# A change to a kernel

A Trainium2 kernel in raw Bass. Each change is traced through the code before it is run; then its result is given, and at the end why.

## The inputs

From the reference program:

~~~python
D_MODEL = 1024
BATCH = 1
SEQ = 256
DEPTH = 2
CHUNK = 64
HEAD_DIM = 128
MIX_WIDTH = D_MODEL
RET_WIDTH = MIX_WIDTH // 2
SB_WIDTH = MIX_WIDTH - RET_WIDTH
N_RET_HEADS = RET_WIDTH // HEAD_DIM
N_SB_HEADS = SB_WIDTH // HEAD_DIM
D_FF = ((8 * D_MODEL // 3 + 255) // 256) * 256
SB_BLOCK = 128
ROPE_BASE = 10000.0
EPS = 1e-6
IN_WIDTHS = (RET_WIDTH, RET_WIDTH, RET_WIDTH, RET_WIDTH, SB_WIDTH, SB_WIDTH, SB_WIDTH)
IN_WIDTH = sum(IN_WIDTHS)
IN_SPLITS = tuple(int(c) for c in np.cumsum(IN_WIDTHS)[:-1])
GRID_W = 64
CTX_LEN = 256
N_MOD = 9
D_FF_2 = int(math.ceil(8 * D_MODEL / 3 / 128)) * 128
FFN_RES = 0.5
NEG_INF = -1e30
A_WIDTH = D_MODEL // 4
A_HEADS = 4
A_HEAD_DIM = A_WIDTH // A_HEADS
CHUNK_2 = 128
B_WIDTH = D_MODEL // 2
B_HEADS = 4
B_V_DIM = B_WIDTH // B_HEADS
B_QK_DIM = B_V_DIM // 2
C_WIDTH = D_MODEL // 4
C_HEAD_DIM = 64
C_HEADS = C_WIDTH // C_HEAD_DIM
C_KV_HEADS = 2
C_GROUP = C_HEADS // C_KV_HEADS
WINDOW = 128
BLK = 128
W_UV_A = 2 * A_WIDTH
def setup_inputs(seed=0):
    out = dict(first_inputs(seed))
    for name, value in second_inputs(seed + 1).items():
        if name != "x":
            out[name + "_2"] = value
    return out
def setup_inputs(seed=0):
    import zlib
    import numpy as np
    out = dict(_drawn_inputs(seed))
    spreads = {}
    factors = {'ret_norm_g': 5.776,
     'sb_norm_g': 3.325,
     'norm2_g': 3.087,
     'final_g': 2.813,
     'norm_pre_2': 4.546,
     'norm_post_2': 5.186,
     'gmlp_v_gain_2': 25.357,
     'gmlp_b_s_2': 73.425,
     'diff_subln_2': 200.0,
     'swa_sink_2': 8.0}
    for name, (base, spread) in spreads.items():
        noise = np.random.default_rng([zlib.crc32(name.encode()), seed]).standard_normal(out[name].shape)
        drawn = base * np.exp(spread * noise) if base else spread * noise
        out[name] = __import__('jax').numpy.asarray(drawn.astype(out[name].dtype))
    for name, factor in factors.items():
        out[name] = (out[name] * factor).astype(out[name].dtype)
    return out
~~~

## The kernel

This version passes the check below. Parts that the changes do not touch are left out, as marked.

~~~python
from collections import Counter
from contextlib import ExitStack
import math
import concourse.bass as bass
from concourse import mybir
F32 = mybir.dt.float32
F32R = mybir.dt.float32r
ALU = mybir.AluOpType
ACT = mybir.ActivationFunctionType
AX_X = mybir.AxisListType.X
P = 128
D = 1024
# ... lines 13 to 18 left out
RING = 4
UNIT = 1024
CH = 512
# ... lines 22 to 25 left out
MOD_CHUNKS = N_MOD * D // CH
# ... lines 27 to 35 left out
LEAD, TRAIL = 0, 1
def across(s, c=1):
    return s["kind"] == "ffn" and s["tw"] == 4 and c > 0
def pair_banks(q):
    return ((0, 1), (6, 7), (4, 5))[q % 3]
def by_tile(s, g):
    return s["tt"] == 4 and g == len(s["groups"]) - 1
# ... lines 43 to 48 left out
def plan():
    subs = []
    for l in range(DEPTH):
        subs.append(dict(kind="ret", blk=1, l=l, tw=2, tt=2, chunks=WIN1_CHUNKS, k=KD))
        subs.append(dict(kind="ffn", blk=1, l=l, tw=2, tt=2, chunks=GU_CHUNKS, k=KF))
    for l in range(DEPTH):
        last = l == DEPTH - 1
        subs.append(dict(kind="ffn", blk=2, l=l, j=0, tw=4, tt=4, chunks=GU_CHUNKS, k=KF))
        subs.append(dict(kind="mix", blk=2, l=l, j=1, tw=4, tt=2 if last else 4, chunks=WIN2_CHUNKS, k=KD))
        t = 2 if last else 4
        subs.append(dict(kind="ffn", blk=2, l=l, j=2, tw=t, tt=t, chunks=GU_CHUNKS, k=KF))
    unit = silu = a = xs = f = f_act = pairs = 0
    for i, s in enumerate(subs):
# ... lines 62 to 67 left out
        if s["kind"] == "ret":
            s["cols"] = [c0 // CH for c0 in (SQ, SK, RQ, RK, SV, RV, RG)]
# ... lines 70 to 74 left out
        s["u_tall"] = unit
        unit += s["k"]
        sizes = [4, 4, 2, 4, 4, 4] if s["k"] == KF else [4, 4]
        s["groups"] = [list(range(sum(sizes[:g]), sum(sizes[:g + 1]))) for g in range(len(sizes))]
        s["silu0"], s["pair0"] = silu, pairs
        silu += s["tw"] * (1 if across(s) else s["chunks"]) * (s["kind"] == "ffn")
        pairs += 2 * (s["chunks"] - 1) * across(s)
        s["a0"] = a
        a += 2 * s["k"]
        s["xs0"], s["f0"], s["f_act0"] = [], [], []
        for st in (LEAD, TRAIL):
# ... lines 86 to 89 left out
            f += 4 if s["tw"] == 4 else (2 if s["blk"] == 1 else 1)
            f_act += 4 if s["tw"] == 4 else (0 if s["blk"] == 1 else 1)
    return subs, unit
SUBS, N_UNITS = plan()
def progress():
    done, taken, share = {}, {}, {}
    count = tiles = 0
    for s in SUBS:
# ... lines 98 to 108 left out
        number = s["a0"]
        for group in s["groups"]:
            for st in (LEAD, TRAIL):
                for k in group:
                    count += 1
                    done[s["u_tall"] + k, st] = count
                    share[s["u_tall"] + k, st] = number
                    number += 1
    return done, taken, share
DONE, TAKEN, SHARE = progress()
def mod_plan():
    groups, pieces, sum_at, cols_at = [], [], {}, {}
    def host(g, units, summed, ctx=True):
        pieces.extend(units)
        sum_at[summed] = cols_at[summed + 4] = len(groups)
        groups.append((g, ctx))
    def lead_passes(s, first, each):
        return [u for u, count in zip(first, each) for _ in range(count)]
    for i, g in ((1, 0), (3, 1)):
# ... lines 128 to 146 stand in the diff
        out += [s["u_wide"] + 4 * c + u for c in s["cols"] for u in range(4)]
        out += [s["u_tall"] + k for k in s["rows"]]
    return out
WEIGHTS = weight_units()
STICK_FIRST = (4, 5, 6, 7, 0, 1, 2, 3)
SPLIT_BEFORE = 2
def jobs_of(s):
    tiles = (2, 3, 0, 1) if s["tt"] == 4 else (0, 1)
    out = [("B", hg, t) for hg in range(4) for t in tiles]
    for there in ([(2, 3), (0, 1)] if s["tt"] == 4 else [(0, 1)]):
        out += [("C", hg, t) for hg in (4, 5) for t in there]
    return out
STEPS = [{2: {5: [0], 6: [1], 7: [2]},
          3: {i: [3 + i] for i in range(8)},
# ... lines 161 to 169 left out
def steps_left(s):
    return range(max(max(v) for v in STEPS[s["l"]][4].values()) + 1, LAST_STEP[s["l"]] + 1)
# ... lines 172 to 177 left out
def build(nc, a, out):
    ctx = ExitStack()
    with ctx:
        cursor = [max(nc.sbuf_base + 31, 16512) // 32 * 32]
        places = {}
        def at(name, shape, dt, offset):
            return nc.alloc_sbuf_tensor_at(name, shape, dt, offset=offset)
        def region(name, size):
            places[name] = cursor[0]
            cursor[0] += (size + 31) // 32 * 32
            assert cursor[0] <= nc.sbuf_usable_end, (name, cursor[0])
            return places[name]
        def sb(name, shape, dt=F32):
            return at(name, shape, dt, region(name, 4 * math.prod(shape[1:])))
        raw = sb("raw", [P, RING, UNIT])
        whi = sb("whi", [P, RING, UNIT], F32R)
        wlo = sb("wlo", [P, RING, UNIT], F32R)
        x = sb("x", [P, 4, D])
        ahi = sb("ahi", [P, 1024], F32R)
        alo = sb("alo", [P, 1024], F32R)
        rows = sb("rows", [P, 4, D])
        r_m = region("m", 16384)
        mraw = at("mraw", [P, 4, 2, CH], F32, r_m)
        macc = at("macc", [P, 2, 4, CH], F32, places["rows"])
        macc_r = at("macc_r", [P, 1, 4, CH], F32, places["x"] + 8192)
        prob = at("prob", [P, 2, 2, 512], F32, r_m)
        vsq = at("vsq", [P, 4, 256], F32, r_m + 8192)
        ws = at("ws", [P, 4, P], F32, r_m + 12288)
        wmask = at("wmask", [P, 2, 256], F32, r_m + 14336)
        r_x = region("xs", 32768)
        xhi = at("xhi", [P, KD, 512], F32R, r_x)
        xlo = at("xlo", [P, KD, 512], F32R, r_x + 16384)
        xhi1 = at("xhi1", [P, KD, 256], F32R, r_x)
        xlo1 = at("xlo1", [P, KD, 256], F32R, r_x + 8192)
        es = at("es", [P, 4, 384], F32, r_x + 16384)
        wts = at("wts", [P, 4, 384], F32, r_x + 22528)
        qkT = at("qkT", [P, 2, 512], F32, r_x + 28672)
        zs = at("zs", [P, 4, 384], F32, places["rows"] + 8192)
        mixT2 = at("mixT2", [P, KD, 512], F32, r_x)
        kThi = at("kThi", [P, 2, 512], F32R, places["ahi"])
        kTlo = at("kTlo", [P, 2, 512], F32R, places["alo"])
# ... lines 219 to 250 left out
        mrow = sb("mrow", [P, CH])
# ... lines 252 to 257 left out
        lamw = at("lamw", [P, DEPTH, 4, 64], F32, places["rows"] + 12288)
        lprod = at("lprod", [P, DEPTH, 2, 64], F32, places["rows"] + 8192)
# ... lines 260 to 278 left out
        ps = ctx.enter_context(nc.psum_tensor("ps", [P, 8 * BANK], F32))
        def bank(b, lo=0, hi=BANK):
            return ps[:, BANK * b + lo:BANK * b + hi]
        def sem(name):
            return ctx.enter_context(nc.semaphore(name))
# ... lines 284 to 289 left out
        raw_landed = [sem(f"raw_landed{i}") for i in range(RING)]
# ... lines 291 to 296 left out
        a_split = sem("a_split")
        w_split = sem("w_split")
        unit_done = sem("unit_done")
        mod_added = sem("mod_added")
        mod_summed = sem("mod_summed")
        gate_ready = sem("gate_ready")
# ... lines 303 to 305 left out
        mod_taken = sem("mod_taken")
# ... lines 307 to 352 left out
        g_copied = sem("g_copied")
        gelu_done = sem("gelu_done")
        max_ready = sem("max_ready")
        exp_ready = sem("exp_ready")
        prob_ready = sem("prob_ready")
        wT_ready = sem("wT_ready")
        wT_copied = sem("wT_copied")
        mix_ready = sem("mix_ready")
        mixT_dve = sem("mixT_dve")
        mixT_act = sem("mixT_act")
        gains = nc.dram_tensor("gains", (2, D), F32).ap()
        n_small, n_late, n_block2 = 3, 4, 4
        LATE_AT = {6: ("cs1", cs1), 8: ("tri", tri), 9: ("future", future), 12: ("rmask", rmask)}
        BLOCK2_AT = {20: ("bmod", bmod), 22: ("cs2", cs2), 23: ("post", post), 24: ("bcol", bcol)}
        CTX_AT = SUBS[3]["u_wide"] + 16
        block = ctx.enter_context(nc.Block())
        def accumulator(q):
            return macc_r if GROUPS[q][0] == 8 else macc
        def c_n1(l):
            return l
        def c_n2(l):
            return 2 + l
        def c_mix1(l):
            return 4 + l
        C_FINAL = 6
        def c_pre(l, j):
            return 7 + 3 * l + j
        def c_post(l, j):
            return 3 * l + j
        def rows_wanted(s):
            if s["blk"] == 2:
                return s["tt"] // 2
            return int(s["kind"] == "ffn" and s["l"] == DEPTH - 1)
        def wide_bank(s, c, st, i):
            if not wide_tiles(s, c, 1 - st):
# ... lines 388 to 400 left out
        for s in SUBS[:-1]:
            count += {"ffn": 0, "ret": 2, "mix": 2 + s["tt"] // 2}[s["kind"]]
            for st in (LEAD, TRAIL):
                count += len(s["tall"][st]) if s["blk"] == 2 else 2 * (s["i"] == 2 * DEPTH - 1 and st == TRAIL)
                count += len(SUBS[s["i"] + 1]["wide"][st])
                RSTD_AT[s["i"] + 1, st] = count
        def taken_at(s, c0, st=TRAIL):
            return LEAD4 + TAKEN[s["i"], s["cols"].index(c0 // CH), st]
        def operand(s):
            return (xhi1, xlo1) if s["blk"] == 1 else (xhi, xlo)
# ... lines 411 to 413 left out
        for s in SUBS:
# ... lines 415 to 421 left out
                    X_AT["final", t] = count
        X_LAST = [X_AT[len(SUBS) - 1, t] for t in (0, 1)]
        @block.sync
        def _(sp):
            def load_main(u, slot, first=False):
                if not first:
                    sp.wait_ge(w_split, u - RING + 1)
                sp.dma_start(raw[:, slot, :], a["w"][WEIGHTS[u]]).then_inc(raw_landed[slot], 16)
            def load_mod(p):
                if p >= 4:
                    sp.wait_ge(mod_added, p - 3)
                k, half = p % (2 * KD) // 2, p % 2
                c0 = 4 * GROUPS[p // (2 * KD)][0] + 2 * half
                chunks = a["w_mod"].rearrange("(c u) p n -> c u p n", u=4)[c0:c0 + 2, k // 2]
# ... lines 436 to 447 stand in the diff
                sp.dma_start(dst[tuple([slice(None)] * len(dst.shape))], src).then_inc(sem_, 16)
            def load_x(t):
                sp.dma_start(x[:, t, :], a["x"][0, P * t:P * t + P, :]).then_inc(x_landed[t], 16)
            load_main(0, 0, first=True)
            load_x(0)
            constant("ident", ident, ident_landed)
            constant("cols", cols, cols_landed)
            load_main(1, 1, first=True)
            load_x(1)
            load_main(2, 2, first=True)
            load_main(3, 3, first=True)
            for name, dst in (("cT", cT), ("lam", lamw), ("sink", sink)):
                constant(name, dst, small_landed, name != "cT")
            for u in range(RING, N_UNITS):
                load_main(u, u % RING)
                if u in LATE_AT:
                    name, dst = LATE_AT[u]
                    constant(name, dst, late_landed)
                if u in BLOCK2_AT:
# ... lines 467 to 473 stand in the diff
                load_mods(u)
                if u == SUBS[2 * DEPTH]["u_wide"]:
                    sp.wait_ge(a_split, SUBS[2 * DEPTH - 2]["a0"] + 1)
                    constant("vgain", vgain, vgain_landed, True)
            for t in range(2):
                sp.wait_ge(x_ready, X_LAST[t])
                sp.dma_start(out[0, P * t:P * t + P, :], x[:, t, :]).then_inc(out_landed, 16)
            sp.wait_ge(out_landed, 32)
        @block.tensor
        def _(pe):
            n = Counter()
            pe.sem_inc(hT_done, LEAD4)
            def mm(o, lhsT, rhs, start, stop):
                return nc.tensor.matmul(o, lhsT, rhs, start=start, stop=stop, skip_group_check=True)
            def before_the_end(s):
                return 2 if s["blk"] == 1 else 3
            def transposes_in(s, st, which=(0, 1)):
                tiles = s["wide"][st]
                nt = len(tiles)
                if s["blk"] == 2 and 0 in which:
                    n["xn"] += nt
                for i, t in enumerate(tiles):
                    if i not in which:
                        continue
                    if s["blk"] == 2:
# ... lines 499 to 503 left out
                    source = rows if s["blk"] == 2 else x
# ... lines 505 to 510 left out
            def mod_sum(q):
                parts = 2 if GROUPS[q][1] else 1
                pe.wait_ge(mod_added, 2 * KD * (q + 1))
# ... lines 514 to 519 left out
                last.then_inc(mod_summed, 1)
            def mod_columns(g):
                pe.wait_ge(mod_rows, g + 1)
                if g:
                    pe.wait_ge(mod_taken, g)
# ... lines 525 to 527 left out
            def modulation(u):
                if u in SUM_AT:
                    mod_sum(SUM_AT[u])
                if u in COLS_AT:
                    mod_columns(COLS_AT[u])
# ... lines 533 to 541 left out
            def wide_pass(s, c, st):
                tiles = wide_tiles(s, c, st)
                nt = len(s["wide"][st])
                for u in range(4 if tiles else 0):
                    unit = s["u_wide"] + 4 * c + u
                    slot = unit % RING
# ... lines 548 to 550 left out
                    first = c == 0 or not wide_tiles(s, c - 1, st)
                    if first:
# ... lines 553 to 566 left out
                    for kk in range(2):
# ... lines 568 to 574 left out
                        hi, lo = (w[:, slot, CH * kk:CH * kk + CH] for w in (whi, wlo))
# ... lines 576 to 580 left out
                    if first:
# ... lines 582 to 587 left out
                    for k in (2 * u, 2 * u + 1):
                        hi = whi[:, slot, CH * (k % 2):CH * (k % 2) + CH]
# ... lines 590 to 595 left out
                    if u == 1 and s["kind"] == "ffn":
# ... lines 597 to 604 left out
            def across_pass(s, c):
                for u in range(4):
                    unit = s["u_wide"] + 4 * c + u
                    slot = unit % RING
                    pe.wait_ge(w_split, unit + 1)
                    for kk in range(2):
                        k = 2 * u + kk
                        for pair in range(2):
# ... lines 613 to 619 left out
                            for part, b in enumerate(pair_banks(q)):
                                c0 = CH * kk + 256 * part + P * pair
# ... lines 622 to 631 left out
            def wide(s):
                for c in range(s["chunks"]):
                    if across(s, c):
                        across_pass(s, c)
                        continue
# ... lines 637 to 640 left out
            def tall_pass(s, nxt, g, st):
                tiles = s["tall"][st]
                w = P * len(tiles)
                group = s["groups"][g]
                if g == 0:
# ... lines 646 to 648 left out
                    pe.wait_ge(mod_taken, sum(u < s["u_tall"] for u in COLS_AT))
# ... lines 650 to 656 left out
                turns = [(k, (0, 1)[:len(tiles)]) for k in group]
                if by_tile(s, g):
                    turns = [(k, (i,)) for i in range(2) for k in group]
                for k, which in turns:
# ... lines 661 to 674 left out
                    unit = s["u_tall"] + k
                    slot, aslot = unit % RING, (SHARE[unit, st] - s["a0"]) % slots(s)
# ... lines 677 to 679 left out
                    for i in which:
                        ah = ahi[:, w * aslot + P * i:w * aslot + P * i + P]
                        for h in range(2):
                            hi, lo = (v[:, slot, CH * h:CH * h + CH] for v in (whi, wlo))
# ... lines 684 to 686 left out
                    pe.wait_ge(a_split, SHARE[unit, st] + 1)
                    for i in which:
                        al = alo[:, w * aslot + P * i:w * aslot + P * i + P]
                        for h in range(2):
                            last = mm(bank(tall_bank(st, i) + h), al, whi[:, slot, CH * h:CH * h + CH], False, final)
# ... lines 692 to 697 left out
                    if g == 0 and st == LEAD and s["kind"] == "ffn" and not across(s) and k == (0 if len(tiles) == 2 else 1):
                        gate_transposes(s, s["chunks"] - 1, TRAIL)
            def tall(s, nxt):
                for g in range(len(s["groups"])):
                    for st in (LEAD, TRAIL):
                        if s["kind"] == "mix" and s["tt"] == 4 and g == 0 and st == LEAD:
                            continue
                        tall_pass(s, nxt, g, st)
            def lead_units(s, i, group):
                for k in group:
                    unit = s["u_tall"] + k
                    slot, aslot = unit % RING, (SHARE[unit, LEAD] - s["a0"]) % slots(s)
                    pe.wait_ge(w_split, unit + 1)
                    pe.wait_ge(a_split, SHARE[unit, LEAD] + 1)
                    ah, al = (v[:, 256 * aslot + P * i:256 * aslot + P * i + P] for v in (ahi, alo))
                    for h in range(2):
                        hi, lo = (v[:, slot, CH * h:CH * h + CH] for v in (whi, wlo))
# ... lines 715 to 720 left out
            def attention1(s, c, slot):
# ... lines 722 to 760 left out
                def values(i):
                    if i < 4:
                        pe.wait_ge(chunk_taken, taken_at(s, SV))
                        pe.wait_ge(w_ready, 4 * l + i + 1)
                        c0 = SV + P * i
                    else:
                        pe.wait_ge(chunk_taken, taken_at(s, RV))
                        pe.wait_ge(z_taken, 8 * l + i + 1)
                        c0 = RV + P * (i - 4)
                    if i % 4 < 2:
                        pe.wait_ge(qkT_copied, 8 * l + i + 3)
                    else:
                        pe.wait_ge(o_copied, 8 * l + i - 1)
                    w, b = wts[:, i % 4, :], (2, 7)[i % 2]
                    mm(bank(b, 0, P), w[:, 0:P], proj1[:, 0, c0:c0 + P], True, True)
                    mm(bank(b, P, 2 * P), w[:, P:2 * P], proj1[:, 0, c0:c0 + P], True, False)
                    mm(bank(b, P, 2 * P), w[:, 2 * P:3 * P], proj1[:, 1, c0:c0 + P], False, True).then_inc(v_ready, 1)
                if c in (2, 6):
                    p0 = 0 if c == 2 else 4
                    if slot < 4:
                        transposes(p0 + slot)
                    if 1 <= slot < 5:
                        scores(p0 + slot - 1)
# ... lines 784 to 787 left out
                if c == 5 and 1 <= slot < 5:
                    values(slot - 1)
                if c == 6:
                    if slot in (5, 6):
                        mix_transposes1(s, (slot - 3,), (1, 5)[slot - 5])
                    if slot >= 4:
                        values(slot)
# ... lines 795 to 833 left out
            def step2(s, j):
# ... lines 835 to 873 left out
                def values(i):
                    kind, hg, t = jobs[i]
                    pe.wait_ge(wT_copied, jj + i + 1)
                    if i:
                        pe.wait_ge(o_copied, HEADS * DEPTH + jj + i)
                    pe.wait_ge(qkT_copied, HEADS * DEPTH + 6 * l + turned_before(l, j))
                    tiles = (0, 1, 2, 3) if t < 2 else (2, 3)
                    for m, (c0, width) in enumerate([(VB + P * hg, P)] if kind == "B" else [(VC, 64), (VC + 64, 64)]):
                        pe.wait_ge(chunk_taken, taken_at(s, c0))
                        for k, kt in enumerate(tiles):
                            last = mm(bank(7, 64 * m, 64 * m + width), wT[:, i % 2, m, P * k:P * k + P],
                                      proj2[:, kt, c0:c0 + width], k == 0, k == len(tiles) - 1)
                    last.then_inc(v_ready, 1)
# ... lines 887 to 890 left out
                if 0 <= j - 3 < len(jobs):
                    values(j - 3)
# ... lines 893 to 942 left out
            for s in SUBS:
# ... lines 944 to 946 left out
                tall(s, SUBS[s["i"] + 1] if s["i"] + 1 < len(SUBS) else None)
# ... lines 948 to 954 left out
        def _(act):
# ... lines 956 to 961 left out
            def split_hi(u):
                slot = u % RING
                if u >= RING:
                    act.wait_ge(unit_done, DONE[u - RING, TRAIL])
                act.wait_ge(raw_landed[slot], 16 * (u // RING + 1))
                nc.scalar.copy(whi[:, slot, :], raw[:, slot, :]).then_inc(hi_done, 1)
            def share_hi(s, k, st):
                src = hid if s["kind"] == "ffn" else (mixT1 if s["kind"] == "ret" else mixT2)
                tiles = s["tall"][st]
                w, number = P * len(tiles), SHARE[s["u_tall"] + k, st]
                before = number - slots(s)
                if before >= s["a0"]:
                    act.wait_ge(unit_done, PASS_OF[before])
                aslot = (number - s["a0"]) % slots(s)
# ... lines 976 to 979 left out
            def operand_hi(s, st, trail=None):
# ... lines 981 to 984 left out
                if s["blk"] == 2:
                    act.wait_ge(cols_ready, 2 + s["i"] - 2 * DEPTH)
                if nt == 2:
# ... lines 988 to 1018 left out
                    if trail:
                        t = trail["tall"][TRAIL][0]
                        n["first"] += 1
                        act.wait_ge(rstd_first, n["first"])
# ... lines 1023 to 1030 left out
                if s["blk"] == 2:
# ... lines 1032 to 1054 left out
            def square_tile(s, st, i):
# ... lines 1056 to 1060 left out
                else:
                    act.wait_ge(unit_done, DONE[s["u_tall"] + s["k"] - 1, st])
                for h in range(2):
                    if h:
                        act.wait_ge(z_halves, 2 * n["z"] + 1)
                    nc.scalar.activation(squares[:, t, CH * h:CH * h + CH], bank(tall_bank(st, i) + h), ACT.Square,
# ... lines 1067 to 1071 left out
            def turn(s, nxt, st):
# ... lines 1073 to 1082 left out
                if s is not None and s["blk"] == 2:
# ... lines 1084 to 1116 left out
            def silus(s, c, st):
                tiles = wide_tiles(s, c, st)
                act.wait_ge(unit_done, DONE[s["u_wide"] + 4 * c + 3, st])
                for i in range(len(tiles)):
# ... lines 1121 to 1123 left out
                    if s["blk"] == 1:
# ... lines 1125 to 1145 left out
            def wide_across(s):
                for c in range(1, s["chunks"]):
# ... lines 1148 to 1151 left out
                    for u in range(4):
# ... lines 1153 to 1155 left out
                        if last:
                            share_hi(s, s["groups"][0][u], LEAD)
                            split_hi(s["u_tall"] + u)
                        else:
                            split_hi(s["u_wide"] + 4 * c + 4 + u)
            def proj_out(s, c, st):
# ... lines 1162 to 1165 left out
                for i, t in enumerate(tiles):
                    src = bank(wide_bank(s, c, st, i))
                    c0 = CH * s["cols"][c]
                    if s["kind"] == "mix" and c0 == UV and not gelu_later(s, st):
                        nc.scalar.activation(dst[:, t, c0:c0 + CH], src, ACT.Gelu_apprx_tanh).then_inc(chunk_taken, 1)
                    elif s["kind"] == "mix":
                        nc.scalar.copy(dst[:, t, c0:c0 + CH], src).then_inc(chunk_taken, 1)
                    else:
                        act.wait_ge(rstd_ready, RSTD_AT[s["i"], st])
                        nc.scalar.activation(dst[:, t, c0:c0 + CH], src, ACT.Silu if c0 == RG else ACT.Copy,
# ... lines 1176 to 1178 left out
            def gelu(s):
                for t in (0, 1):
                    act.wait_ge(chunk_taken, all_taken(s))
                    nc.scalar.activation(proj2[:, t, UV:UV + CH], proj2[:, t, UV:UV + CH],
# ... lines 1183 to 1206 left out
            def wide(s):
# ... lines 1208 to 1210 left out
                ffn = s["kind"] == "ffn"
                for c in range(1 if across(s) else s["chunks"]):
                    if c and ffn:
# ... lines 1214 to 1219 left out
                    if ffn:
# ... lines 1221 to 1226 left out
                    if not following and ffn:
                        act.wait_ge(chunk_taken, LEAD4 + TAKEN[s["i"], c - 1, TRAIL])
                        for k in s["groups"][0][:2]:
                            share_hi(s, k, LEAD)
                            split_hi(s["u_tall"] + k)
                    if ffn:
# ... lines 1233 to 1235 left out
                    if not following and ffn:
                        for k in s["groups"][0][2:]:
                            share_hi(s, k, LEAD)
                            split_hi(s["u_tall"] + k)
                if across(s):
                    wide_across(s)
                elif ffn:
                    silus(s, s["chunks"] - 1, TRAIL)
                    hidden_out(s, s["chunks"] - 1, TRAIL)
            def tall(s):
                for g, group in enumerate(s["groups"]):
                    for st in (LEAD, TRAIL):
                        if s["kind"] == "ffn" and g == 0 and st == LEAD:
                            act.wait_ge(chunk_taken, all_taken(s))
                            continue
                        if s["kind"] != "ffn" and g == 0:
                            continue
                        if by_tile(s, g) and st == TRAIL:
                            square_tile(s, LEAD, 0)
                            for k in group[:3]:
                                share_hi(s, k, TRAIL)
                            square_x(s["tall"][LEAD][0], X_AT[s["i"], s["tall"][LEAD][0]])
                            share_hi(s, group[3], TRAIL)
                            continue
                        for k in group:
                            share_hi(s, k, st)
                            if st == LEAD and not (g == 0 and k < SPLIT_BEFORE):
                                split_hi(s["u_tall"] + k)
            def attention1(s, c):
# ... lines 1265 to 1307 left out
                if c == 7:
                    units = [s["u_tall"] + k for k in range(4)]
# ... lines 1310 to 1346 left out
            def heads_turned(s, j):
                l = s["l"]
                if j in TURNED[l]:
                    hg = TURNED[l][j]
                    if hg == 0:
                        act.wait_ge(x_ready, X_AT[s["i"] - 1, SUBS[s["i"] - 1]["tall"][TRAIL][-1]])
# ... lines 1353 to 1445 left out
            for st in (LEAD, TRAIL):
                turn(None, SUBS[0], st)
# ... lines 1448 to 1451 left out
            for i, s in enumerate(SUBS):
# ... lines 1453 to 1458 left out
                for st in (LEAD, TRAIL):
                    if i + 1 < len(SUBS):
                        turn(s, SUBS[i + 1], st)
# ... lines 1462 to 1464 left out
        def _(dve):
# ... lines 1466 to 1470 left out
            def split_lo(u):
                slot = u % RING
# ... lines 1473 to 1475 left out
                modulation(u - RING - 1)
                if u >= SUBS[2 * DEPTH]["u_wide"]:
                    mod_pieces(u)
            def mod_pieces(u):
                for p, after in enumerate(PIECE_UNIT):
                    if after == u:
                        mod_piece(p)
            def mod_piece(p):
# ... lines 1484 to 1486 left out
                if k:
                    dve.wait_ge(mod_added, p - 1)
                elif q:
                    dve.wait_ge(mod_summed, q)
                for i in range(2 if GROUPS[q][1] else 1):
# ... lines 1492 to 1496 left out
                last.then_inc(mod_added, 1)
            def mod_rows_out(g):
                dve.wait_ge(mod_summed, g + 1)
                if g:
                    dve.wait_ge(mod_cols, g)
                nc.vector.tensor_copy(mrow[:, :], bank(2)).then_inc(mod_rows, 1)
            def mod_out(g):
                dve.wait_ge(block2_landed, 16 * n_block2)
                dve.wait_ge(mod_cols, g + 1)
                src = bank(3).rearrange("p (n c) -> p n c", n=4)
                for j in range(4):
                    l, c = divmod(4 * GROUPS[g][0] + j, MOD_CHUNKS)
                    last = nc.vector.tensor_tensor(modT[:, l, 4 * c:4 * c + 4, :], src[:, :, 32 * j:32 * j + 2],
                                                   bmod[:, l, 4 * c:4 * c + 4].unsqueeze(2).broadcast_to([P, 4, 2]), ALU.add)
                last.then_inc(mod_taken, 1)
            def modulation(u):
                if u in SUM_AT:
# ... lines 1514 to 1522 stand in the diff
                nc.vector.tensor_scalar(ms[:, t:t + 1], sq[:, t:t + 1], EPS, None, ALU.add).then_inc(ms_ready, 1)
            def rstd_wait():
                n["rstd"] += 1
                dve.wait_ge(rstd_ready, n["rstd"])
            def rstd_passed(s):
                n["rstd"] += 2 * (s["blk"] == 1)
            def normed_row(t):
                rstd_wait()
                nc.vector.tensor_scalar(rows[:, t, :], x[:, t, :], rstd[:, t:t + 1], None, ALU.mult).then_inc(xn_ready, 1)
            def operand_lo(s, st, trail=None, launch=False):
                tiles = s["wide"][st]
                nt = len(tiles)
                at0, w = P * tiles[0], P * nt
                dve.wait_ge(xs_ready, s["xs0"][st])
                if s["blk"] == 2:
# ... lines 1538 to 1589 left out
                if s["blk"] == 2:
# ... lines 1591 to 1601 left out
                else:
# ... lines 1603 to 1615 left out
                    if st == LEAD and s["i"]:
                        add_y1(SUBS[s["i"] - 1], TRAIL)
# ... lines 1618 to 1622 left out
            def add_y1(s, st):
                t = s["tall"][st][0]
                dve.wait_ge(unit_done, DONE[s["u_tall"] + s["k"] - 1, st])
                b = tall_bank(st, 0)
                nc.vector.tensor_tensor(x[:, t, :], x[:, t, :], ps[:, BANK * b:BANK * b + D], ALU.add).then_inc(x_ready, 1)
            def out_tile(s, st, i):
# ... lines 1629 to 1634 left out
                else:
                    dve.wait_ge(unit_done, DONE[s["u_tall"] + s["k"] - 1, st])
                for h in (1, 0):
                    if h == 0:
                        dve.wait_ge(sqy_halves, 2 * n["z"] + 1)
                    nc.vector.tensor_tensor(rows[:, t, CH * h:CH * h + CH], bank(tall_bank(st, i) + h),
                                            grow[:, ctx_of(tiles), CH * h:CH * h + CH], ALU.mult).then_inc(z_halves, 1)
# ... lines 1642 to 1660 left out
            def turn(s, nxt, st):
                tiles = nxt["wide"][st]
                first = nxt["u_wide"]
                if s is not None and s["tt"] == 4:
                    if st == LEAD:
# ... lines 1666 to 1671 left out
                        split_lo(first)
                    operand_lo(nxt, st, s if st == LEAD else None)
                    return
                if nxt["blk"] == 1:
# ... lines 1676 to 1682 left out
                    if st == LEAD:
                        split_lo(first)
                elif s["i"] == 2 * DEPTH - 1:
                    add_y1(s, st)
                    if st == LEAD:
# ... lines 1688 to 1690 left out
                        split_lo(first)
                        split_lo(first + 1)
# ... lines 1693 to 1704 left out
                else:
# ... lines 1706 to 1710 left out
                    if st == LEAD:
                        split_lo(first)
                        if len(tiles) == 2:
                            split_lo(first + 1)
                operand_lo(nxt, st)
            def gates(s, c, st):
                tiles = wide_tiles(s, c, st)
                for i in range(len(tiles)):
# ... lines 1719 to 1722 left out
                    if s["blk"] == 1:
# ... lines 1724 to 1728 left out
            def share_lo(s, k, st):
                src = hid if s["kind"] == "ffn" else (mixT1 if s["kind"] == "ret" else mixT2)
                tiles = s["tall"][st]
                w, number = P * len(tiles), SHARE[s["u_tall"] + k, st]
                aslot = (number - s["a0"]) % slots(s)
                dve.wait_ge(a_hi_done, number + 1)
                row = s["rows"][k]
                nc.vector.tensor_tensor(alo[:, w * aslot:w * aslot + w], src[:, row, P * tiles[0]:P * tiles[0] + w],
                                        ahi[:, w * aslot:w * aslot + w].bitcast(F32), ALU.subtract).then_inc(a_split, 1)
            def wide(s):
                ffn = s["kind"] == "ffn"
# ... lines 1740 to 1743 left out
                for c in range(1 if across(s) else s["chunks"]):
                    if c and ffn:
                        gates(s, c - 1, TRAIL)
                        if s["blk"] == 1:
                            mod_pieces(s["u_wide"] + 4 * c + 3)
                    if ffn:
# ... lines 1750 to 1757 left out
                    elif ffn:
                        for k in s["groups"][0]:
                            share_lo(s, k, LEAD)
                            split_lo(s["u_tall"] + k)
                if across(s):
                    wide_across(s)
                elif ffn:
# ... lines 1765 to 1770 left out
            def wide_across(s):
                for c in range(1, s["chunks"]):
# ... lines 1773 to 1775 left out
                    for u in range(4):
# ... lines 1777 to 1779 left out
                        if last:
                            share_lo(s, s["groups"][0][u], LEAD)
                            split_lo(s["u_tall"] + u)
                        else:
                            split_lo(s["u_wide"] + 4 * c + 4 + u)
            def tall(s, nxt):
                for g, group in enumerate(s["groups"]):
                    if nxt is not None and nxt["blk"] == 2 and g == len(s["groups"]) - 1:
                        dve.wait_ge(gains_stored, 16 * n["g"])
                        dve.wait_ge(mod_taken, sum(u < nxt["u_wide"] for u in COLS_AT))
                        sub_columns(nxt)
                    for st in (LEAD, TRAIL):
                        if s["kind"] == "ffn" and g == 0 and st == LEAD:
                            continue
                        if s["kind"] != "ffn" and g == 0:
                            continue
                        if by_tile(s, g) and st == TRAIL:
                            out_tile(s, LEAD, 0)
                            share_lo(s, group[0], TRAIL)
                            share_lo(s, group[1], TRAIL)
                            add_tile(s, LEAD, 0)
                            share_lo(s, group[2], TRAIL)
                            share_lo(s, group[3], TRAIL)
                            mean_square(s["tall"][LEAD][0])
                            continue
                        for k in group:
                            share_lo(s, k, st)
                            if st == LEAD and not (g == 0 and k < SPLIT_BEFORE):
                                split_lo(s["u_tall"] + k)
                        if s["blk"] == 1 and s["kind"] == "ffn" and st == TRAIL:
                            mod_pieces(s["u_tall"] + group[-1])
            def attention1(s, c, u=0):
                l = s["l"]
                scale = float(P) ** -0.5
                def stick_scores(p):
                    dve.wait_ge(z_ready, 8 * l + p + 1)
                    nc.vector.scalar_tensor_tensor(zs[:, p, :], bank((3, 6)[p % 2], 0, 384), scale, future[:, :], ALU.mult,
                                                   ALU.add).then_inc(z_taken, 1)
                def decay(h):
                    g = 8 * l + h
                    dve.wait_ge(z_ready, g + 4 + 1)
                    dve.wait_ge(v_ready, g + 1)
                    nc.vector.tensor_tensor(wts[:, h, :], bank((3, 6)[h % 2], 0, 384), rmask[:, h, :], ALU.mult).then_inc(z_taken, 1)
                def softplus(p):
                    dve.wait_ge(l_ready, 4 * l + p + 1)
                    dve.wait_ge(z_taken, 8 * l + p + 1)
                    nc.vector.scalar_tensor_tensor(es[:, p, :], zs[:, p, :], 0.0, es[:, p, :], ALU.max, ALU.add).then_inc(lm_ready, 1)
                def exponent(p):
# ... lines 1828 to 1885 left out
                if c == 7:
                    units = [s["u_tall"] + k for k in range(4)]
# ... lines 1888 to 1962 left out
            def step2(s, j, unit=None):
# ... lines 1964 to 1991 left out
                def weights(i):
# ... lines 1993 to 1995 left out
                    if kind == "B":
                        p0, p1 = prob[:, i % 2, 0, 0:w], prob[:, i % 2, 1, 0:w]
                        link(nc.vector.reciprocal(r, d))
                        link(nc.vector.scalar_tensor_tensor(ratio[:, :], r[:, 1:2], nlam[:, l:l + 1], d[:, 0:1], ALU.mult, ALU.mult))
                        nc.vector.scalar_tensor_tensor(p0, p1, ratio[:, 0:1], p0, ALU.mult, ALU.add).then_inc(prob_ready, 1)
# ... lines 2001 to 2131 left out
                    whole(s, 12)
                    dve.wait_ge(tr_ready, tr + 3)
                    mix_out2(s, LEAD, 0, 2)
                dve.wait_ge(mixT_dve, n["mixT"])
                dve.wait_ge(mixT_act, n["mixT"])
            def gate_columns(s):
                l, j = s["l"], s["j"]
                weight = 1.0 if j == 1 else 0.5
                for st in range(s["tt"] // 2):
                    gt = modT[:, l, (3 * j + 2) * KD:(3 * j + 3) * KD, st]
                    last = nc.vector.scalar_tensor_tensor(gcol[:, st, :], gt, weight, post[:, c_post(l, j), :], ALU.mult, ALU.mult)
                return last
            def sub_columns(s):
                l, j = s["l"], s["j"]
# ... lines 2146 to 2152 stand in the diff
                    nc.vector.memset(mixcol[:, 6:8], 1.0)
                    for k in range(2, 6):
                        last = nc.vector.tensor_scalar(mixcol[:, k:k + 1], cols[:, 13 + l, 0:1], 1.0 - LAM_INIT[l], None, ALU.mult)
                last.then_inc(cols_ready, 1)
            dve.sem_inc(gate_done, LEAD4)
            link(nc.vector.memset(unit_col[:, :, :], 0.0))
            for i in range(2):
                nc.vector.memset(unit_col[:, i, i:i + 1], 1.0)
            nc.vector.memset(ones[:, :], 1.0)
            nc.vector.memset(zero[:, :], 0.0)
            link(nc.vector.memset(mhalf[:, :], -0.5))
            dve.wait_ge(ident_landed, 16)
            dve.wait_ge(cols_landed, 16)
            for st in (LEAD, TRAIL):
                turn(None, SUBS[0], st)
# ... lines 2168 to 2176 left out
            for i, s in enumerate(SUBS):
                nxt = SUBS[i + 1] if i + 1 < len(SUBS) else None
                rstd_passed(s)
                n["g"] += rows_wanted(s)
                if s["blk"] == 1 and rows_wanted(s):
# ... lines 2182 to 2194 left out
        def _(pool):
            n = Counter()
            def link(ins):
                n["link"] += 1
                ins.then_inc(pool_link, 1)
                pool.wait_ge(pool_link, n["link"])
            def inverse_root(m, m0=0, ready=rstd_ready):
                n["ms"] += 1
                pool.wait_ge(ms_ready, n["ms"])
                nc.gpsimd.tensor_tensor(rstd[:, m0:m], ms[:, m0:m], mhalf[:, m0:m], ALU.pow).then_inc(ready, 1)
            def inverse_roots(tiles):
                for t in tiles:
                    inverse_root(t + 1, t)
            def gain_rows(s):
                streams = rows_wanted(s)
                if not streams:
# ... lines 2211 to 2218 stand in the diff
                    pool.wait_ge(x_ready, X_AT[s["i"] - 1, SUBS[s["i"] - 1]["tall"][TRAIL][-1]])
                for st in range(streams):
                    pool.dma_start(gains[st].rearrange("(k p) -> p k", p=P), gcol[:, st, :],
                                   allow_slow_non_contiguous=True).then_inc(gains_stored, 16)
                n["g"] += streams
                if s["kind"] != "mix":
                    gain_rows_in(s, streams)
            def gain_rows_in(s, streams):
                pool.wait_ge(gains_stored, 16 * n["g"])
                if s["kind"] == "mix":
                    pool.wait_ge(z_ready, HEADS * DEPTH + J0[s["l"]] + len(jobs_of(s)))
                for st in range(streams):
                    pool.dma_start(grow[:, st, :], gains[st].partition_broadcast(P)).then_inc(grow_ready, 16)
            def rope(view, cos, tmp, swap):
# ... lines 2233 to 2256 left out
            def rope_second(s):
                pool.wait_ge(block2_landed, 16 * n_block2)
                for c0, w in ((KB, 256), (QC, 256), (QB, 512), (KB + 256, 256), (KC, 128)):
                    last = max(s["cols"].index(c) for c in range(c0 // CH, (c0 + w - 1) // CH + 1))
# ... lines 2261 to 2270 left out
                            swap.append((t5[:, :, :, b, :], v5[:, :, :, 1 - b, :],
                                         s5[:, :, b, :].unsqueeze(1).broadcast_to([P, g, 2, 16])))
                        t28 = t2.rearrange("p (h c) -> p h c", h=g)
                        rope(v8, cos, (t18, t28), swap)
                        pool.sem_inc(rope_done, 1)
            pool.wait_ge(dve_link, 2)
            for st in (LEAD, TRAIL):
                inverse_roots(SUBS[0]["wide"][st])
            for i, s in enumerate(SUBS):
                nxt = SUBS[i + 1] if i + 1 < len(SUBS) else None
                gain_rows(s)
                if s["kind"] == "ret":
                    rope_first(s)
# ... lines 2284 to 2290 stand in the diff
                    if s["l"] == 0:
                        inverse_roots_of_heads(0, 8)
                        inverse_root(16, 8)
                        inverse_roots_of_heads(8, 16)
                        gain_rows_in(s, rows_wanted(s))
                        inverse_root(8, 0)
                    else:
                        inverse_roots_of_heads(0, 4)
                        inverse_roots_of_heads(4, 8)
                        gain_rows_in(s, rows_wanted(s))
                        inverse_root(8, 0)
                for st in (LEAD, TRAIL):
                    if s["tt"] == 4:
# ... lines 2304 to 2306 left out
                        continue
                    if s["blk"] == 2:
# ... lines 2309 to 2348 left out
def kernel(**inputs):
# ... lines 2350 to 2355 left out
    def wide_units(*mats):
        w = CH // len(mats)
        m = [a.reshape(KD, P, -1, w) for a in mats]
        m = np.stack(m, 3)
        m = m.reshape(4, 2, P, -1, CH).transpose(3, 0, 2, 1, 4)
# ... lines 2361 to 2379 left out
    arrays = dict(
        x=v["x"], ctx=v["ctx_2"],
# ... lines 2382 to 2402 left out
~~~

## The check

Each version is built for the chip and then run in the instruction-level simulator with its race detector on. The run must end, and the outputs must be finite and agree with the reference within bounds. A version can fail by a data race, a semaphore race, a deadlock, NaN or inf, wrong values, a read of memory that it has not written, or a refusal by the build. The simulator fills memory that was never written with NaN and refuses most reads of bytes that still belong to an earlier tile.

## Change 1, to the kernel above

~~~diff
--- before.py
+++ after.py
@@ -128,19 +128,18 @@
         s = SUBS[i]
         chunks = [s["u_wide"] + 4 * c + 3 for c in range(1, s["chunks"])]
         host(g, lead_passes(s, chunks, [2, 1] * 4 + [2, 2]), s["u_wide"] + 41)
-        if i == 1:
-            groups_end = [s["u_tall"] + group[-1] for group in s["groups"]]
-            host(8, lead_passes(s, groups_end, [3, 3, 1, 3, 3, 3]), SUBS[3]["u_wide"] + 1, ctx=False)
     for i, g in ((4, 2), (6, 4), (7, 6)):
         first = SUBS[i]["u_wide"] + 4
         host(g, range(first, first + 16), first + 13)
         host(g + 1, range(first + 16, first + 32), first + 29, ctx=g + 1 < 7)
+    first = SUBS[9]["u_wide"] + 6
+    host(8, range(first, first + 32, 2), first + 31, ctx=False)
     return groups, pieces, sum_at, cols_at
 GROUPS, PIECE_UNIT, SUM_AT, COLS_AT = mod_plan()
 N_PIECES = len(PIECE_UNIT)
 assert sorted(g for g, _ in GROUPS) == list(range(2 * MOD_CHUNKS * DEPTH // KD)) and N_PIECES == 144
-N_P4 = 80
-LATE_GATE = [g for g, _ in GROUPS].index(4)
+N_P4, N_P9 = 64, 128
+LATE_GATES = {[g for g, _ in GROUPS].index(g): i for g, i in ((4, 6), (8, 9))}
 def weight_units():
     out = []
     for s in SUBS:
@@ -436,12 +435,13 @@
                 src = chunks[:, :, CH * (k % 2):CH * (k % 2) + CH].rearrange("c p n -> p c n")
                 sp.dma_start(mraw[:, p % 4, :, :], src).then_inc(mraw_landed[p % 4], 16)
             def load_mods(u):
-                if u == SUBS[6]["u_wide"] + 2:
-                    sp.wait_ge(a_split, SUBS[6]["a0"])
-                    for p in range(N_P4, N_P4 + 4):
-                        load_mod(p)
+                for i, p0 in ((6, N_P4), (9, N_P9)):
+                    if u == SUBS[i]["u_wide"] + 2:
+                        sp.wait_ge(a_split, SUBS[i]["a0"])
+                        for p in range(p0, p0 + 4):
+                            load_mod(p)
                 for p in range(4, N_PIECES):
-                    if p not in range(N_P4, N_P4 + 4) and PIECE_UNIT[p - 4] + RING + 1 == u:
+                    if p // 4 not in (N_P4 // 4, N_P9 // 4) and PIECE_UNIT[p - 4] + RING + 1 == u:
                         load_mod(p)
             def constant(name, dst, sem_, broadcast=False):
                 src = a[name].partition_broadcast(P) if broadcast else a[name]
@@ -467,7 +467,6 @@
                     name, dst = BLOCK2_AT[u]
                     constant(name, dst, block2_landed)
                 if u == CTX_AT:
-                    sp.wait_ge(mod_summed, 2)
                     sp.dma_start(x[:, 2:4, :], a["ctx"].rearrange("b (t p) d -> p (b t) d", p=P)).then_inc(ctx_landed, 16)
                 if u in (26, 27, 28, 29):
                     load_mod(u - 26)
@@ -1514,9 +1513,9 @@
                     mod_rows_out(SUM_AT[u])
                 if u in COLS_AT:
                     mod_out(COLS_AT[u])
-                    if COLS_AT[u] == LATE_GATE:
-                        dve.wait_ge(mod_taken, LATE_GATE + 1)
-                        gate_columns(SUBS[6]).then_inc(gate_ready, 1)
+                    if COLS_AT[u] in LATE_GATES:
+                        dve.wait_ge(mod_taken, COLS_AT[u] + 1)
+                        gate_columns(SUBS[LATE_GATES[COLS_AT[u]]]).then_inc(gate_ready, 1)
             def mean_square(t):
                 n["sq"] += 1
                 dve.wait_ge(sq_done, n["sq"])
@@ -2146,7 +2145,7 @@
                 for st in range(s["tw"] // 2):
                     sc = modT[:, l, (3 * j + 1) * KD:(3 * j + 2) * KD, st]
                     last = nc.vector.scalar_tensor_tensor(acol[:, st, :], sc, 1.0, cols[:, c_pre(l, j), :], ALU.add, ALU.mult)
-                if s["i"] != 6:
+                if s["i"] not in LATE_GATES.values():
                     last = gate_columns(s)
                 if j == 1:
                     nc.vector.memset(mixcol[:, 0:2], 1.0)
@@ -2211,8 +2210,8 @@
                     return
                 n["cols"] += 1
                 pool.wait_ge(cols_ready, n["cols"])
-                if s["i"] == 6:
-                    pool.wait_ge(gate_ready, 1)
+                if s["i"] in LATE_GATES.values():
+                    pool.wait_ge(gate_ready, (6, 9).index(s["i"]) + 1)
                 if s["i"] == 2 * DEPTH:
                     pool.wait_ge(x_ready, X_AT["final", 1])
                 else:
@@ -2284,7 +2283,7 @@
                     for i0 in (8, 0):
                         inverse_roots_of_heads(i0, i0 + 8)
                 if s["kind"] == "mix":
-                    pool.wait_ge(mod_added, N_P4 if s["l"] == 0 else N_PIECES)
+                    pool.wait_ge(mod_added, N_P4 if s["l"] == 0 else N_P9)
                     pool.dma_start(ws[:, :, :], a["ws"][s["l"]]).then_inc(ws_landed, 16)
                     pool.dma_start(wmask[:, :, :], a["wmask"]).then_inc(ws_landed, 16)
                     rope_second(s)
~~~

### Trace

1. The diff, hunk by hunk.
   - `mod_plan`: group 8 leaves SUBS[1]/SUBS[3] and is hosted in SUBS[9]. Its pieces sit at every second unit from `u_wide + 6`, its sum at `first + 31`, its columns 4 units later.
   - Constants: `N_P4` goes from 80 to 64, `N_P9 = 128` is new, and `LATE_GATES` maps positions of groups 4 and 8 to subs 6 and 9.
   - `load_mods`: a second four-piece prefetch into `mraw`, behind `a_split >= SUBS[9]["a0"]`.
   - Context load: `sp.wait_ge(mod_summed, 2)` goes. It touches `x[:, 2:4]`.
   - `modulation` on the Vector queue: a late `gate_columns` for sub 9 too, with `gate_ready`.
   - `sub_columns`: sub 9 no longer computes gates there.
   - `gain_rows`: waits `gate_ready` 1 or 2.
   - Pool, mix: the `mod_added` wait for l=1 is 128 instead of 144.

2. Numbers. The subs are 0 ret, 1 ffn, 2 ret, 3 ffn, 4 ffn, 5 mix, 6 ffn (l=0, j=2), 7 ffn (l=1, j=0), 8 mix (l=1), 9 ffn (l=1, j=2, tw=tt=2). D_FF is 2816, so an ffn has 11 chunks, 44 wide units and 22 tall units. MOD_CHUNKS is 9·1024/512 = 18.

3. Piece order. The hosting order is g0 (0..15), g1 (16..31), g2 (32..47), g3 (48..63), g4 (64..79), g5, g6, g7 (112..127), g8 (128..143). `lead_passes` yields 3·4+4 = 16, and `range(first, first + 32, 2)` yields 16. The total is 144 and groups 0 to 8 each appear once, so the assert holds. `N_P4 = 64` and `N_P9 = 128` match the first pieces of g4 and g8. `LATE_GATES` is {4: 6, 8: 9}.

4. Loads of group 8. At SP unit `u_wide + 2`, pieces 128..131 go into slots 0..3. `load_mod(128)` also waits `mod_added >= 125`, which group 7 supplies. Piece 132 loads at PIECE_UNIT[128]+5 = `u_wide + 11` and is needed at `u_wide + 14`. The last, 143, loads at `u_wide + 28 + 5` = +33 and is used at +36. `p // 4 not in (16, 32)` excludes exactly 64..67 and 128..131, so nothing loads twice.

5. Does the prefetch overwrite `prob`, `vsq`, `ws` or `wmask`, which share `r_m`? It waits for every share of SUBS[8] (`a_split` at `SUBS[9]["a0"]`), and those shares read the finished mix rows. Some mix lines are left out. On what is printed, all values that feed those shares precede it.

6. Mix l=1 on Pool waits for 128, that is all of groups 0..7, before loading `ws`. Group 8 is not yet in `mraw`, so 128 is the right count; 144 would have hung.

7. Context load. The removed wait guarded `macc_r`, which lies at `places["x"] + 8192`, tiles 2 and 3. `accumulator(q)` picks it only for group 8. That group now runs in SUBS[9], so the old conflict is gone at CTX_AT. SUBS[9] has tw=2 and SUBS[8] has tt=2, so tiles 2 and 3 of `x` have no later printed consumer.

8. PE and Vector at the end of SUBS[9]. The sum is at `u_wide + 37` and the columns at `u_wide + 41`. `tall_pass` at g=0 waits `mod_taken` for columns below `u_tall` = `u_wide + 44`, a count of 9. Vector reaches `mod_out(8)` through `modulation(u - RING - 1)` in `split_lo(u_wide + 46)` = `u_tall + 2`, issued in `wide` for group 0. ACT's copy for that unit needs DONE of `u_wide + 42`, a wide unit. No cycle appears in the printed lines; the bank waits of `mod_sum` are left out.

9. Late gate. Vector waits `mod_taken >= 9`, then writes `gcol` and raises `gate_ready` to 2. Pool's `(6, 9).index(9) + 1` = 2 matches, and sub 6 still waits 1. The `link`-style wait on its own `mod_taken` covers the same-engine read after write.

10. What else in group 8 does anyone need? `mod_out` writes `divmod(4 * 8 + j, 18)` = (1, 14), (1, 15), (1, 16), (1, 17), so `modT[:, 1, 56:72, :]`. Gates for j=2 are `(3*2+2)*8 : (3*2+3)*8` = 64:72. The scale in `sub_columns` is `(3 * j + 1) * KD:(3 * j + 2) * KD` = 56:64. Group 8 therefore holds the scale as well as the gate of sub 9.

11. Compare group 4: chunks 16..19 give (0,16), (0,17), (1,0), (1,1). These are l=0 columns 64:72, the gate of sub 6, and l=1 columns 0:8, the shift of sub 7. Sub 6's scale, 56:64 with l=0, comes from chunks 14 and 15 in group 3, hosted in SUBS[4]. Delaying group 4 delays only a gate for its host. Group 8 differs.

12. When is the scale read? In Vector's `tall(SUBS[8], nxt=SUBS[9])`, last group: `dve.wait_ge(mod_taken, sum(u < nxt["u_wide"] for u in COLS_AT))` then `sub_columns(nxt)`. Group 8's columns unit is `u_wide + 41`, so it is not counted. The wait is for 8, all met, and there is no hang. `sc = modT[:, 1, 56:64, 0]` is read then, before piece 128 is even loaded. Before the change the columns stood at `SUBS[3]["u_wide"] + 5`, long before.

13. Does anything else write `modT[:, 1, 56:64]`? Group 7 covers chunks 28..31, (1,10)..(1,13), columns 40:56. `mod_out` is the only printed writer, and no printed line fills `modT`. Its allocation and part of the set-up are left out. As printed, the bytes are unwritten and hold NaN. `acol = (sc + 1.0) * cols` becomes NaN, feeds the operand of SUBS[9], the matmuls, and then `x` tiles 0 and 1, which are stored to `out`.

14. Could it be a race instead? Reader and later writer of those columns are both on the Vector queue, the read long before, with semaphore waits between; this is a wrong order in the program rather than an unordered pair.

15. Forecast: plan counts, loads, buffers and the late gate hold. The scale of sub 9 is consumed a whole sub before group 8 produces it, on every schedule. The run should end with NaN spreading from `acol` into the output. The same fault could be named a read of unwritten memory; NaN is the likelier sign, since unwritten bytes are filled with it.

Verdict before the run: it produces NaN or inf (chance of passing: 4 in 100).

### Result

The version read memory that it had not written, or went out of bounds.

~~~text
RuntimeError: Attempt to read data for sbuf tensor modT_104 (id: 61) accessed memory that's uninitialized
~~~

## Trying a fix

Steps 10 to 13 found this: the uninitialized `modT_104` bytes are `modT[:, 1, 56:64, 0]`, SUBS[9]'s scale in group 8. The columns must precede `sub_columns`; SUBS[7] is the last host before r_m returns to the mix, but needs `macc`, because `macc_r` would overwrite x tiles 2 and 3.

~~~diff
--- before.py
+++ after.py
@@ -132,13 +132,14 @@
         first = SUBS[i]["u_wide"] + 4
         host(g, range(first, first + 16), first + 13)
-        host(g + 1, range(first + 16, first + 32), first + 29, ctx=g + 1 < 7)
-    first = SUBS[9]["u_wide"] + 6
-    host(8, range(first, first + 32, 2), first + 31, ctx=False)
+        if i < 7:
+            host(g + 1, range(first + 16, first + 32), first + 29)
+    host(7, [first + 16 + p // 2 for p in range(16)], first + 21, ctx=False)
+    host(8, [first + 24 + p // 2 for p in range(16)], first + 29, ctx=False)
     return groups, pieces, sum_at, cols_at
 GROUPS, PIECE_UNIT, SUM_AT, COLS_AT = mod_plan()
 N_PIECES = len(PIECE_UNIT)
 assert sorted(g for g, _ in GROUPS) == list(range(2 * MOD_CHUNKS * DEPTH // KD)) and N_PIECES == 144
-N_P4, N_P9 = 64, 128
-LATE_GATES = {[g for g, _ in GROUPS].index(g): i for g, i in ((4, 6), (8, 9))}
+N_P4 = 64
+LATE_GATES = {[g for g, _ in GROUPS].index(g): i for g, i in ((4, 6),)}
 def weight_units():
     out = []
@@ -367,5 +368,5 @@
         block = ctx.enter_context(nc.Block())
         def accumulator(q):
-            return macc_r if GROUPS[q][0] == 8 else macc
+            return macc
         def c_n1(l):
             return l
@@ -436,5 +437,5 @@
                 sp.dma_start(mraw[:, p % 4, :, :], src).then_inc(mraw_landed[p % 4], 16)
             def load_mods(u):
-                for i, p0 in ((6, N_P4), (9, N_P9)):
+                for i, p0 in ((6, N_P4),):
                     if u == SUBS[i]["u_wide"] + 2:
                         sp.wait_ge(a_split, SUBS[i]["a0"])
@@ -442,5 +443,5 @@
                             load_mod(p)
                 for p in range(4, N_PIECES):
-                    if p // 4 not in (N_P4 // 4, N_P9 // 4) and PIECE_UNIT[p - 4] + RING + 1 == u:
+                    if p // 4 != N_P4 // 4 and PIECE_UNIT[p - 4] + RING + 1 == u:
                         load_mod(p)
             def constant(name, dst, sem_, broadcast=False):
@@ -2284,5 +2285,5 @@
                         inverse_roots_of_heads(i0, i0 + 8)
                 if s["kind"] == "mix":
-                    pool.wait_ge(mod_added, N_P4 if s["l"] == 0 else N_P9)
+                    pool.wait_ge(mod_added, N_P4 if s["l"] == 0 else N_PIECES)
                     pool.dma_start(ws[:, :, :], a["ws"][s["l"]]).then_inc(ws_landed, 16)
                     pool.dma_start(wmask[:, :, :], a["wmask"]).then_inc(ws_landed, 16)
~~~

Group 8's columns now stand at SUBS[7]'s `u_wide + 37`, so `sub_columns(SUBS[9])` waits for nine and reads written bytes. Two pieces per unit remain safe for the four `mraw` slots: piece p+4 comes two units after p. Sums eight units apart leave room for rows, columns and `mod_out`. The total stays 144. The left-out lines of `mod_sum` and `mod_piece` are the remaining risk; passing is likely. Chance of passing: 83 in 100.

The patched version passed the check.

The pass confirms that with group 8 hosted in SUBS[7] the scale is written before it is read, in the simulator; the patched version was not run on a chip. The patch cures the fault. It gives up hosting group 8 in SUBS[9], with the second prefetch and late gate, but keeps block 1 free of group 8 and the context load without its wait. No run tested a hunk alone, `accumulator` included.

## Why change 1 failed

The deciding rule comes from the code: a write may move later only as far as the first reader of any slice it fills, unless that reader moves with it. The change delayed `gate_columns` together with its gate, but `sub_columns(SUBS[9])` kept its place in the last tall group of SUBS[8].

Before the change, group 8's columns stood at `SUBS[3]["u_wide"] + 5`, so the wait over `COLS_AT` counted all nine groups. A chip would compute with a wrong scale: the program order gives it leftover bytes there. Not run on a chip.

The trace in hindsight. The cause was found, but the predicted symptom was wrong. Steps 10 and 12 decided it. Step 13's "becomes NaN, feeds the operand of SUBS[9]" and step 15's "The run should end with NaN" are false: the simulator refused the read of `modT` itself, so nothing spread. Step 15 did mention the uninitialized read, but ranked it second. The result settles step 13's doubt about an unseen set-up write: the bytes read were unwritten. The message names only the tensor; the columns and the reading instruction follow from the printed code. Steps 5 and 8 rested partly on left-out mix and `mod_sum` lines. The failing run stopped before SUBS[9], and the patched version no longer hosts group 8 there, so neither run tests those two steps.

To carry over. When a computation of packed columns is moved later, list every slice its group writes and find the first reader of each; delaying one consumer does not cover the others, and a wait derived from the plan may drop its count without hanging.
